# A change to a kernel

A Trainium2 kernel in raw Bass. Each change is traced through the code before it is run; then its result is given, and at the end why.

## The inputs

From the reference program:

~~~python
D_MODEL = 2048
BATCH = 1
SEQ = 256
DEPTH = 2
MIX_WIDTH = D_MODEL
HEAD_DIM = 128
ATTN_WIDTH = MIX_WIDTH // 2
N_HEADS = ATTN_WIDTH // HEAD_DIM
POOL_WIDTH = MIX_WIDTH - ATTN_WIDTH
POOL_WINDOWS = (2, 4, 8, 16)
N_POOL_GROUPS = len(POOL_WINDOWS)
POOL_GROUP = POOL_WIDTH // N_POOL_GROUPS
IN_WIDTH = 3 * ATTN_WIDTH + POOL_WIDTH
DILATED_CONFIGS = ((128, 1), (512, 4), (2048, 16))
Q_BLOCK = 64
ROPE_DIM = HEAD_DIM // 4
ROPE_THETA = 500000.0
D_FF = 4 * D_MODEL
EPS = 1e-6
NEG_BIG = -1e30
kernel_name = "hybrid_dilated_attn_multiscale_pool_encoder"
_drawn_inputs = setup_inputs
def setup_inputs(seed: int = 0) -> dict:
    key = jax.random.key(seed)
    ks = jax.random.split(key, 16)
    f32 = jnp.float32
    def gain(k, n):
        return 1.0 + 0.05 * jax.random.normal(k, (DEPTH, n), f32)
    x = jax.random.normal(ks[0], (BATCH, SEQ, D_MODEL), f32)
    positions = jnp.broadcast_to(jnp.arange(SEQ, dtype=jnp.int32), (BATCH, SEQ))
    return {
        "x": x,
        "positions": positions,
        "g_mix_pre": gain(ks[1], D_MODEL),
        "w_in": jax.random.normal(ks[2], (DEPTH, D_MODEL, IN_WIDTH), f32) * D_MODEL ** -0.5,
        "g_attn_out": gain(ks[3], ATTN_WIDTH),
        "w_pool": jax.random.normal(ks[4], (DEPTH, N_POOL_GROUPS, POOL_GROUP, POOL_GROUP), f32) * POOL_GROUP ** -0.5,
        "pool_scale": 1.0 + 0.1 * jax.random.normal(ks[5], (DEPTH, POOL_WIDTH), f32),
        "g_pool_out": gain(ks[6], POOL_WIDTH),
        "w_out": jax.random.normal(ks[7], (DEPTH, MIX_WIDTH, D_MODEL), f32) * MIX_WIDTH ** -0.5,
        "g_mix_post": gain(ks[8], D_MODEL),
        "g_ffn_pre": gain(ks[9], D_MODEL),
        "w_up": jax.random.normal(ks[10], (DEPTH, D_MODEL, D_FF), f32) * D_MODEL ** -0.5,
        "w_down": jax.random.normal(ks[11], (DEPTH, D_FF, D_MODEL), f32) * D_FF ** -0.5,
        "g_ffn_post": gain(ks[12], D_MODEL),
    }
def setup_inputs(seed=0):
    import zlib
    import numpy as np
    out = dict(_drawn_inputs(seed))
    spreads = {}
    factors = {}
    for name, (base, spread) in spreads.items():
        noise = np.random.default_rng([zlib.crc32(name.encode()), seed]).standard_normal(out[name].shape)
        drawn = base * np.exp(spread * noise) if base else spread * noise
        out[name] = __import__('jax').numpy.asarray(drawn.astype(out[name].dtype))
    for name, factor in factors.items():
        out[name] = (out[name] * factor).astype(out[name].dtype)
    return out
~~~

## The kernel

This version passes the check below. Parts that the changes do not touch are left out, as marked.

~~~python
import numpy as np
import concourse.bass as bass
from concourse import mybir
F32 = mybir.dt.float32
F32R = mybir.dt.float32r
I32 = mybir.dt.int32
ALU = mybir.AluOpType
ACT = mybir.ActivationFunctionType
AX = mybir.AxisListType
P = 128
D = 2048
SEQ = 256
DEPTH = 2
T = SEQ // P
HALF_W = D // 2
# ... lines 16 to 19 left out
ROPE = 32
# ... lines 21 to 23 left out
CH = 512
KT = D // P
PAIRS = 4
FF_GROUPS = D_FF // D
UNITS_A = 8
CHUNKS = D // CH
# ... lines 30 to 51 left out
G_MIX, G_FFN, G_ATTN, G_POOL, G_SCALE, G_LAYER = 0, 16, 32, 40, 48, 56
# ... lines 53 to 62 left out
RING = 2 * PAIRS
RAW = PAIRS
# ... lines 65 to 69 left out
def build(nc, x_in, positions, g_mix_pre, w_in, g_attn_out, w_pool, pool_scale, g_pool_out,
          w_out, g_mix_post, g_ffn_pre, w_up, w_down, g_ffn_post, out):
    top = [((nc.sbuf_base + 31) // 32) * 32]
    def region(nbytes):
        at = top[0]
# ... lines 75 to 77 left out
    def at(name, shape, dtype, offset):
        return nc.alloc_sbuf_tensor_at(name, shape, dtype, offset=offset)
# ... lines 80 to 82 left out
    raw = own("raw", [P, RAW, 2 * CH])
# ... lines 84 to 87 left out
    h_hi, h_lo = h_both[:, :, 0, :], h_both[:, :, 1, :]
# ... lines 89 to 99 left out
    u_sum = [at(f"u_sum{n}", [P, 2, wide_row], F32, r_u + 8 * wide_row * n) for n in range(2)]
    rstd_row = at("rstd_row", [P, SEQ], F32, r_u + 16 * wide_row)
    u_t = at("u_t", [P, 8, wide_row], F32, r_u + 16 * wide_row + 4 * SEQ)
    y_sq = at("y_sq", [P, 2, 2 * SEQ], F32, r_f + 4 * KT * SEQ)
    y_sum = at("y_sum", [P, 2 * SEQ], F32, r_f + 4 * KT * SEQ + 16 * SEQ)
    r_acc = region(4 * T * D)
    acc = at("acc", [P, T, D], F32, r_acc)
    pooled_t = at("pooled_t", [P, 2 * len(WINDOWS), SEQ], F32, r_acc)
    tmp_i = at("tmp_i", [P, T, SEQ], I32, r_acc + 4 * D)
    tmp = [at(f"tmp{n}", [P, T, SEQ], F32, r_acc + 4 * D + 2048 * (n + 1)) for n in range(3)]
    r_qkv = region(4 * 6 * T * CH)
# ... lines 111 to 116 stand in the diff
    xg = at("xg", [P, XG_SLOTS, CH], F32, r_xg)
    rope_tmp = at("rope_tmp", [P, 4, 4, 4, ROPE // 2], F32, r_xg)
    ident = own("ident", [P, P])
    bias = own("bias", [P, T, SEQ])
    over_count = own("over_count", [P, len(WINDOWS), SEQ])
    rows_mix = at("rows_mix", [2 * KT, P], F32, r_f)
    rows_others = at("rows_others", [5 * KT, P], F32, r_f + 4 * P)
    gains_d = own("gains_d", [P, 2, DEPTH + 1, KT])
    gains_half = own("gains_half", [P, 3, DEPTH + 1, KT // 2])
    gain = own("gain", [P, G_LAYER])
# ... lines 127 to 141 left out
    rt_i = own("rt_i", [P, T, ROPE // 2], I32)
    pos_f = own("pos_f", [P, T])
    freq = own("freq", [P, ROPE // 2])
    acc_pair = [nc.alloc_psum_tensor(f"acc_pair{t}", [P, 2, CH], F32) for t in range(T)]
    acc_bank = [pair[:, 0, :] for pair in acc_pair]
    s_bank = [pair[:, 1, :] for pair in acc_pair]
    t_bank = [nc.alloc_psum_tensor(f"t_bank{n}", [P, CH], F32) for n in range(2)]
    o_bank = nc.alloc_psum_tensor("o_bank", [P, CH], F32)
    ssa_bank = nc.alloc_psum_tensor("ssa_bank", [P, CH], F32)
    sem = nc.alloc_semaphore
# ... lines 152 to 159 stand in the diff
    hi_made, lo_made, w_used = sem("hi_made"), sem("lo_made"), sem("w_used")
    acc_done = sem("acc_done")
    acc_free = [sem(f"acc_free{t}") for t in range(T)]
    tb_done = [sem(f"tb_done{n}") for n in range(2)]
    tb_free = [sem(f"tb_free{n}") for n in range(2)]
    x_ready, xg_ready = sem("x_ready"), sem("xg_ready")
    st_hi, st_lo = sem("st_hi"), sem("st_lo")
    h_hi_made, h_lo_made = sem("h_hi_made"), sem("h_lo_made")
    sq_done, mean_ready, rstd_ready = sem("sq_done"), sem("mean_ready"), sem("rstd_ready")
    x_squared = sem("x_squared")
    post_ready, last_ready = sem("post_ready"), sem("last_ready")
    f_ready, fhi_made, flo_made = sem("f_ready"), sem("fhi_made"), sem("flo_made")
    setup_done, gains_turned, gains_ready, gain_ready = (sem("setup_done"), sem("gains_turned"),
                                                         sem("gains_ready"), sem("gain_ready"))
    ident_made, table_step, count_ready, bias_ready = (sem("ident_made"), sem("table_step"),
                                                      sem("count_ready"), sem("bias_ready"))
    angle_ready, rope_table_ready = sem("angle_ready"), sem("rope_table_ready")
    row_done, row_ready = sem("row_done"), sem("row_ready")
    u_step, pooled_ready, y_done = sem("u_step"), sem("pooled_ready"), sem("y_done")
    y_squared, y_hi_made, y_lo_made = sem("y_squared"), sem("y_hi_made"), sem("y_lo_made")
    y_summed, ssy_done = sem("y_summed"), sem("ssy_done")
    rope_step = sem("rope_step")
    s_done, score_ready, max_ready = sem("s_done"), sem("score_ready"), sem("max_ready")
    exp_done, rden_ready, prob_ready = sem("exp_done"), sem("rden_ready"), sem("prob_ready")
    o_done, o_squared, o_summed = sem("o_done"), sem("o_squared"), sem("o_summed")
    ssa_done = sem("ssa_done")
    def h_cols(t):
        return slice(t * P, (t + 1) * P)
    def c_cols(c):
        return slice(c * CH, (c + 1) * CH)
    ld = bass.ds
    def f_out(dst, u, t):
        return dst[:, ld(u * 4, 4), h_cols(t)]
    def f_part(dst, u, b):
        return dst[:, ld(u * 4 + 2 * b, 2), :]
    def h_pair(l, h, i):
        return 2 * (l * 16 + h * 8 + i)
    def result_stands(eng, t, result, hu):
        if t == 0:
            eng.wait_ge(acc_done, result + 1)
        else:
            eng.wait_ge(w_used, RING + PAIRS * hu + PAIRS)
    with nc.Block() as block:
# ... lines 203 to 211 stand in the diff
                                 src.rearrange("a (k p) c -> p (a k) c", p=P)
                                 ).then_inc(raw_loaded[p], 16)
            def load_unit(w, l, row, col, hu):
                load_half(w, l, row, col, hu)
                load_half(w, l, row + HALF_W, col, hu + 1)
            def load_post_row(g, l):
                src = g[ld(l, 1), :].to_broadcast([P, D])
                sp.dma_start(post_row[:, :], src).then_inc(post_row_loaded, 16)
            def load_group(l, g):
                hu = l * HU_LAYER + HU_F + g * HU_GROUP
                with sp.Fori(0, CHUNKS) as u:
# ... lines 223 to 230 stand in the diff
                sp.dma_start(rows_others[row:row + n, :], g.rearrange("l (k p) -> (l k) p", p=P)
                             ).then_inc(others_loaded, 16)
# ... lines 233 to 243 stand in the diff
                             w_pool[ld(l, 1)].rearrange("a g (c p) d -> p (a g c) d", p=P)
                             ).then_inc(pool_w_loaded, 16)
                load_unit(w_in, l, 0, 3 * HALF_W + CH, hu + 4)
                with sp.Fori(1, 6) as u:
                    load_unit(w_in, l, 0, u * CH, hu + 4 + u * 2)
                sp.wait_ge(post_ready, T_INIT + l * POST_LAYER)
                if l > 0:
                    sp.wait_ge(last_ready, l * LAST_LAYER)
                load_post_row(g_mix_post, l)
                with sp.Fori(0, CHUNKS) as c:
                    load_half(w_out, l, HALF_W, c * CH, hu + HU_B1 + c)
# ... lines 255 to 258 left out
                sp.wait_ge(post_ready, T_INIT + l * POST_LAYER + POST_LAYER // 2)
                sp.wait_ge(last_ready, l * LAST_LAYER + 1)
# ... lines 261 to 263 left out
            for t in range(T):
                for c in range(CHUNKS):
                    sp.wait_ge(x_ready, 16 * DEPTH + t * CHUNKS + c + 1)
                    sp.dma_start(out_rows[t][:, c_cols(c)], x[:, t, c_cols(c)]).then_inc(stored, 16)
            sp.wait_ge(stored, 16 * T * CHUNKS)
        @block.tensor
        def _(pe):
            def pair(t, p, hu, half, hi, lo, k0, bank, first, last, result):
                slot = half * PAIRS + p
                begin, end = first and p == 0, last and p == PAIRS - 1
                if begin:
                    pe.wait_ge(acc_free[t], result + 1)
                if t == 0:
                    pe.wait_ge(lo_made, hu * PAIRS + p + 1 + RAW)
                for k in range(2):
                    kt = k0 + 2 * p + k
                    xh, xl = hi[:, kt, h_cols(t)], lo[:, kt, h_cols(t)]
                    wh = w_hi[:, slot, c_cols(k)]
                    wl = w_lo[:, slot, c_cols(k)]
                    pe.matmul(bank[:, :], xh, wh, start=begin and k == 0, stop=False)
                    pe.matmul(bank[:, :], xh, wl, start=False, stop=False)
                    mm = pe.matmul(bank[:, :], xl, wh, start=False, stop=end and k == 1)
                if t == 1:
                    mm.then_inc(w_used, 1)
                elif end:
                    mm.then_inc(acc_done, 1)
            def unit(hu, result, hi, lo, before=None):
                for n in range(4):
                    t, half = n // 2, n % 2
                    for p in range(PAIRS):
                        if before is not None:
                            before(n, p)
                        pair(t, p, hu + half, half, hi, lo, 8 * half, acc_bank[t],
                             half == 0, half == 1, result)
            def turned_unit(hu, result, before=None):
                runs = (("high", (0, 1)), ("low", (0, 1, 2, 3)), ("high", (2, 3, 4, 5)),
                        ("low", (4, 5, 6, 7)), ("high", (6, 7)))
                for b in range(2):
                    pe.wait_ge(acc_free[b], result + 1)
                    reached = 0
                    for part, slots in runs:
                        for slot in slots:
                            half, p = slot // PAIRS, slot % PAIRS
                            again = slot < reached
                            if not again:
# ... lines 309 to 311 left out
                                if b == 0:
                                    pe.wait_ge(lo_made, (hu + half) * PAIRS + p + 1 + RAW)
                            for m in range(2):
                                for k in range(2):
                                    col = k * CH + (2 * b + m) * P
                                    x_both = h_both[:, 2 * slot + k, :, :]
                                    if part == "high":
                                        mm = pe.matmul(acc_pair[b][:, m, :],
# ... lines 320 to 323 left out
                                    else:
                                        mm = pe.matmul(acc_pair[b][:, m, 0:SEQ],
                                                       w_lo[:, slot, col:col + P],
                                                       x_both[:, 0, :], start=False, stop=False)
                            if b == 1 and again:
                                mm.then_inc(w_used, 1)
                    if b == 0:
                        mm.then_inc(acc_done, 1)
            def h_turns(l, h, which):
                for i in which:
                    t, c = i // CHUNKS, i % CHUNKS
                    pe.wait_ge(x_ready, l * 16 + 8 * h + i + 1)
                    if i >= 2:
                        pe.wait_ge(h_lo_made, h_pair(l, h, i - 1))
                    for j in range(4):
                        tr = pe.transpose(t_bank[i % 2][:, h_cols(j)],
                                          x[:, t, c * CH + j * P:c * CH + (j + 1) * P],
                                          ident[:, :])
                    tr.then_inc(tb_done[i % 2], 1)
            def h_first_unit(l, h):
                def before(n, p):
                    if (n, p) == (1, 2):
                        h_turns(l, h, (4, 5))
                    if (n, p) == (2, 1):
                        h_turns(l, h, (6, 7))
                    pe.wait_ge(h_lo_made, h_pair(l, h, 2 * n + p // 2) + p % 2 + 1)
                return before
# ... lines 351 to 379 stand in the diff
                        for t in range(T):
                            mm = pe.matmul(o_bank[:, h_cols(t)],
                                           rstd[:, COL_X1 + t:COL_X1 + t + 1].to_broadcast([P, P]),
                                           ident[:, :], start=True, stop=True)
                        mm.then_inc(row_done, 1)
                turned_unit(hu0 + 2, a0 + 1)
                turned_unit(hu0 + 4, a0 + 2, spread_rstd)
                with pe.Fori(3, 6) as u:
                    unit(hu0 + u * 2, a0 + u, h_hi, h_lo)
                def pool_out(g):
# ... lines 390 to 392 left out
                    for m in range(2):
                        for ct in range(2):
                            mm = pe.matmul(s_bank[g % 2][:, m * SEQ:(m + 1) * SEQ],
                                           w_pool_s[:, 2 * g + ct, m * P:(m + 1) * P],
                                           pooled_t[:, 2 * g + ct, :], start=ct == 0, stop=ct == 1)
                    mm.then_inc(y_done, 1)
                def sum_y():
                    pe.wait_ge(y_summed, l * 4 + 4)
                    for t in range(T):
                        for m in range(2):
                            mm = pe.matmul(ssa_bank[:, T + t:T + t + 1],
                                           y_sum[:, m * SEQ + t * P:m * SEQ + (t + 1) * P],
                                           ones[:, :], start=m == 0, stop=m == 1)
                    mm.then_inc(ssy_done, 1)
                def turn_qk(c):
                    if c == 0:
                        pe.wait_ge(rope_step, l * 12 + 12)
                    for e in range(2):
# ... lines 411 to 413 left out
                        for n, first_unit in enumerate((2, 4)):
                            for t in range(T):
                                tr = pe.transpose(
                                    t_bank[e][:, n * SEQ + t * P:n * SEQ + (t + 1) * P],
                                    proj[:, first_unit + h // 4, t, h_cols(h % 4)], ident[:, :])
                        tr.then_inc(tb_done[e], 1)
                def scores(c):
                    for e in range(2):
# ... lines 422 to 426 left out
                        for t in range(T):
                            mm = pe.matmul(s_bank[e][:, t * SEQ:(t + 1) * SEQ],
                                           qk_t[:, e, h_cols(t)], qk_t[:, e, SEQ:2 * SEQ],
                                           start=True, stop=True)
                        mm.then_inc(s_done, 1)
                def turn_probs(c):
                    for e in range(2):
                        pe.wait_ge(prob_ready, l * HEADS + 2 * c + e + 1)
                        pe.wait_ge(tb_free[e], l * 8 + 2 * c + 1)
                        for kt in range(T):
                            for t in range(T):
                                tr = pe.transpose(
                                    t_bank[e][:, kt * SEQ + t * P:kt * SEQ + (t + 1) * P],
                                    probs[:, e, t, h_cols(kt)], ident[:, :])
                        tr.then_inc(tb_done[e], 1)
                def mix_values(c):
# ... lines 443 to 448 left out
                    for e in range(2):
                        h = 2 * c + e
                        pe.wait_ge(tb_free[e], l * 8 + 2 * c + 2)
                        for kt in range(T):
                            mm = pe.matmul(o_bank[:, e * SEQ:(e + 1) * SEQ],
# ... lines 454 to 487 left out
                for c0 in range(0, CHUNKS, 2):
                    for t in range(T):
                        for c in (c0, c0 + 1):
                            for p in range(PAIRS):
# ... lines 492 to 498 left out
                                if (c, t, p) == (0, 0, 0):
                                    pe.wait_ge(o_summed, l * 4 + 4)
                                    for tt in range(T):
                                        for e in range(2):
                                            o = e * SEQ + tt * P
                                            mm = pe.matmul(ssa_bank[:, tt:tt + 1],
# ... lines 505 to 511 left out
                def turn_f(t):
                    pe.wait_ge(f_ready, l * 32 + t + 1)
                    for j in range(4):
                        tr = pe.transpose(t_bank[t][:, h_cols(j)], act_f[:, t, h_cols(j)],
                                          ident[:, :])
                    tr.then_inc(tb_done[t], 1)
                def group(g, first, last):
                    hu = hu0 + HU_F + g * HU_GROUP
                    r = a0 + ACC_F + g * (2 * CHUNKS)
                    if first:
                        h_before = h_first_unit(l, 1)
# ... lines 523 to 551 left out
        def _(act):
            def split_hi(hu, half, which=range(PAIRS)):
                for p in which:
                    act.wait_ge(raw_loaded[p], hu * 16 + 16)
                    act.wait_ge(w_used, hu * PAIRS + p + 1)
                    act.copy(w_hi[:, half * PAIRS + p, :], raw[:, p, :]).then_inc(hi_made, 1)
            def h_hi_pair(bank, g, dst):
                for n in range(2):
                    for j in (2 * n, 2 * n + 1):
                        hi = act.mul(dst[:, j, :], bank[:, h_cols(j)],
                                     gain[:, g + j:g + j + 1])
                    hi.then_inc(h_hi_made, 1)
            def stationary_hi(i, dst, slot, k):
                act.wait_ge(xg_ready, i + 1)
                act.copy(dst, xg[:, slot, :].rearrange("p (k n) -> p k n", k=k)).then_inc(st_hi, 1)
            def h_chunks(l, h, which):
                for i in which:
                    t, c = i // CHUNKS, i % CHUNKS
                    act.wait_ge(tb_done[i % 2], l * TB_LAYER + (0, TB_H2)[h] + i // 2 + 1)
                    h_hi_pair(t_bank[i % 2], (G_MIX, G_FFN)[h] + 4 * c,
                              h_hi[:, 4 * c:4 * c + 4, h_cols(t)])
# ... lines 573 to 579 stand in the diff
                                   accum_out=ss_x[:, t, c:c + 1]).then_inc(sq_done, 1)
            def activate(l, t):
                result_stands(act, t, l * ACC_LAYER + ACC_F, l * HU_LAYER + HU_F + 1)
                act.activation(act_f[:, t, :], acc_bank[t][:, :], ACT.Relu
                               ).then_inc(acc_free[t], 1)
                act.wait_ge(acc_free[t], 1 + l * ACC_LAYER + ACC_F + 1)
                act.activation(act_f[:, t, :], act_f[:, t, :], ACT.Square
                               ).then_inc(f_ready, 1)
            def h_first_unit(l, h, hu):
                split_hi(hu + 1, 1, (1, 2, 3))
                h_chunks(l, h, (4, 5))
                if h:
                    activate(l, 0)
                else:
                    h_squares(l, h, 0, (0, 1))
                h_chunks(l, h, (6, 7))
                if not h:
                    h_squares(l, h, 0, (2, 3))
            def take_proj(l, u, t):
                act.wait_ge(rstd_ready, T + l * RS_LAYER + RS_X1 + t + 1)
                result_stands(act, t, l * ACC_LAYER + u, l * HU_LAYER + u * 2 + 1)
                act.mul(proj_out(u, t), acc_bank[t][:, :], rstd[:, COL_X1 + t:COL_X1 + t + 1]
                        ).then_inc(acc_free[t], 1)
            def proj_out(u, t):
# ... lines 604 to 628 stand in the diff
                split_hi(hu0 + 3, 1)
                take_proj(l, 0, 1)
                split_hi(hu0 + 4, 0)
                split_hi(hu0 + 5, 1)
                act.wait_ge(row_done, l + 1)
                act.copy(rstd_row[:, :], o_bank[:, 0:SEQ]).then_inc(row_ready, 1)
                split_hi(hu0 + 6, 0)
                split_hi(hu0 + 7, 1)
                with act.Fori(3, 6) as u:
                    take_proj(l, u, 0)
# ... lines 639 to 647 left out
                def y_parts(g):
# ... lines 649 to 651 left out
                    for m in range(2):
                        col = G_SCALE + 2 * g + m
# ... lines 654 to 657 left out
                    for m in range(2):
                        col = G_POOL + 2 * g + m
# ... lines 660 to 670 left out
                def take_qk(c):
                    for e in range(2):
                        act.wait_ge(tb_done[e], l * TB_LAYER + TB_QK + 2 * c + 1)
                        act.copy(qk_t[:, e, :], t_bank[e][:, :]).then_inc(tb_free[e], 1)
# ... lines 675 to 689 left out
                def take_probs_t(c):
                    for e in range(2):
                        act.wait_ge(tb_done[e], l * TB_LAYER + TB_QK + 2 * c + 2)
# ... lines 693 to 800 left out
        def _(dve):
            def split_lo(hu, half, which=range(PAIRS)):
                for p in which:
                    dve.wait_ge(hi_made, hu * PAIRS + p + 1)
                    slot = half * PAIRS + p
                    dve.tensor_tensor(w_lo[:, slot, :], raw[:, p, :],
                                      w_hi[:, slot, :].bitcast(F32), ALU.subtract
                                      ).then_inc(lo_made, 1)
# ... lines 809 to 815 left out
            def mean(col, src):
                dve.tensor_scalar(src, src, 1.0 / D, EPS, ALU.mult, ALU.add,
                                  accum_out=mean_sq[:, col:col + 1]).then_inc(mean_ready, 1)
            def add_posts(l, h, which):
                for i in which:
                    t, c = i // CHUNKS, i % CHUNKS
                    col = (COL_POST2, COL_POST1)[h] + t
# ... lines 823 to 833 left out
                    dve.scalar_tensor_tensor(x[:, t, c_cols(c)], part,
                                             rstd[:, col:col + 1], x[:, t, c_cols(c)],
                                             ALU.mult, ALU.add).then_inc(x_ready, 1)
            def last_gain(l, h, t, result):
                c = CHUNKS - 1
                dve.wait_ge(post_row_loaded, l * 32 + 16 * (2 - h))
                dve.wait_ge(acc_free[t], 1 + result + 1)
                dve.tensor_tensor(xg[:, POST_SLOT[h, t, c], :], acc[:, t, c_cols(c)],
                                  post_row[:, c_cols(c)], ALU.mult).then_inc(last_ready, 1)
            def h_chunks(l, h, which):
                for i in which:
                    t, c = i // CHUNKS, i % CHUNKS
                    g = (G_MIX, G_FFN)[h] + 4 * c
                    for n in range(2):
                        dve.wait_ge(h_hi_made, h_pair(l, h, i) + 2)
                        for j in (2 * n, 2 * n + 1):
                            lo = dve.scalar_tensor_tensor(
                                h_lo[:, 4 * c + j, h_cols(t)], t_bank[i % 2][:, h_cols(j)],
                                gain[:, g + j:g + j + 1],
                                h_hi[:, 4 * c + j, h_cols(t)].bitcast(F32),
                                ALU.mult, ALU.subtract)
# ... lines 855 to 861 stand in the diff
                    dve.scalar_tensor_tensor(xg[:, c % 2, :], part, 1.0, part, ALU.mult, ALU.mult,
                                             accum_out=ss_x[:, 1, c:c + 1]).then_inc(x_squared, 1)
            def mean_x(l, h, t):
                if h or t == 0:
                    dve.wait_ge(sq_done, l * SQ_LAYER + (0, SQ_H2)[h] + 4 + 4 * t)
                else:
                    dve.wait_ge(x_squared, (l + 1) * CHUNKS)
                mean((COL_X1, COL_X2)[h] + t, ss_x[:, t, :])
            def h_first_unit(l, h, hu, late=True):
                if late and h:
                    split_lo(hu + 1, 1, (1,))
                    add_posts(l, h, (4, 5))
                elif late:
                    add_posts(l, h, (4,))
                    split_lo(hu + 1, 1, (1,))
                    h_chunks(l, h, (3,))
                    add_posts(l, h, (5,))
                split_lo(hu + 1, 1, (2, 3))
                if late:
                    add_posts(l, h, (6, 7))
                h_chunks(l, h, range(4, 8))
                if not h:
                    mean_x(l, h, 0)
            dve.sem_inc(lo_made, RAW)
            dve.memset(ones[:, :], 1.0).then_inc(ones_made, 1)
            dve.memset(rstd[:, :], 1.0).then_inc(setup_done, 1)
            dve.memset(gains_d[:, :, DEPTH, :], 0.0).then_inc(setup_done, 1)
            dve.memset(gains_half[:, :, DEPTH, :], 0.0).then_inc(setup_done, 1)
            dve.wait_ge(gains_turned, 1)
            dve.tensor_copy(gain[:, G_MIX:G_MIX + KT], s_bank[0][:, 0:KT]).then_inc(gain_ready, 1)
# ... lines 892 to 933 stand in the diff
                xg0 = l * XG_LAYER
# ... lines 935 to 945 stand in the diff
                    steps[0] += 1
                    ins.then_inc(u_step, 1)
                    dve.wait_ge(u_step, steps[0])
                def turned_u(pos, b):
                    g = 2 * (pos - 1) + b
                    result_stands(dve, b, a0 + pos, hu0 + 2 * pos + 1)
                    dve.tensor_reduce(u_t[:, 2 * g:2 * g + 2, EDGE:EDGE + SEQ],
                                      acc_pair[b][:, :, :].rearrange("p k (s n) -> p k n s", s=2),
                                      AX.X, ALU.add).then_inc(acc_free[b], 1)
                def pool_rows(g):
                    u = u_t[:, 2 * g:2 * g + 2, :]
                    inner = u[:, :, EDGE:EDGE + SEQ]
                    dve.wait_ge(acc_free[g % 2], 1 + a0 + 1 + g // 2 + 1)
# ... lines 959 to 961 left out
                    lo, hi, now = 0, wide_row, u
                    for n in range(g + 1):
                        near, far = ((1, 0), (1, 1), (2, 2), (4, 4))[n]
                        lo, hi = lo + near, hi - far
# ... lines 966 to 973 left out
                    dve.tensor_tensor(part, part, inner, ALU.subtract).then_inc(pooled_ready, 1)
# ... lines 975 to 992 left out
                for t in range(T):
                    dve.wait_ge(acc_free[t], 1 + a0 + 6)
# ... lines 995 to 1001 left out
                    for n, (a, b) in enumerate(((x1, cs), (x2, sn), (x2, cs), (x1, sn))):
                        dve.tensor_tensor(rope_tmp[:, n], a, b, ALU.mult).then_inc(rope_step, 1)
# ... lines 1004 to 1009 left out
                def y_rest(g):
                    dve.wait_ge(y_hi_made, l * 4 + g + 1)
                    for m in range(2):
                        col = G_POOL + 2 * g + m
                        lo = dve.scalar_tensor_tensor(
# ... lines 1015 to 1203 left out
        def _(pool):
# ... lines 1205 to 1208 left out
            def h_first_unit(l, h):
                root(l, (RS_X1, RS_X2)[h], (COL_X1, COL_X2)[h])
                root(l, (RS_X1, RS_X2)[h] + 1, (COL_X1, COL_X2)[h] + 1)
# ... lines 1212 to 1241 left out
            def rope_tables():
                ang, theta_c, r, turns, p1, p2 = (a[:, :, :] for a in rt)
                q = rt_i[:, :, :]
                half = ROPE // 2
# ... lines 1246 to 1313 left out
            def count_rows():
                for n, w in enumerate(WINDOWS):
                    h = w // 2
                    row = over_count[:, n, :]
# ... lines 1318 to 1369 left out
~~~

## The check

Each version is built for the chip and then run in the instruction-level simulator with its race detector on. The run must end, and the outputs must be finite and agree with the reference within bounds. A version can fail by a data race, a semaphore race, a deadlock, NaN or inf, wrong values, a read of memory that it has not written, or a refusal by the build. The simulator fills memory that was never written with NaN and refuses most reads of bytes that still belong to an earlier tile.

## Change 1, to the kernel above

~~~diff
--- before.py
+++ after.py
@@ -111,6 +111,7 @@
     assert r_qkv == r_acc + 4 * T * D
     proj = at("proj", [P, UNITS_A, T, CH], F32, r_acc + 4 * D)
     junk = at("junk", [P, CH], F32, r_qkv + 4 * T * CH)
+    h_f = at("h_f", [P, T, 4, P], F32, r_qkv + 8 * T * CH)
     act_f = at("act_f", [P, T, CH], F32, r_qkv)
     post_row = own("post_row", [P, D])
     r_xg = region(4 * XG_SLOTS * CH)
@@ -152,8 +153,9 @@
     gains_loaded, others_loaded, pos_loaded = (sem("gains_loaded"), sem("others_loaded"),
                                                sem("pos_loaded"))
     ones_made, warm_done = sem("ones_made"), sem("warm_done")
-    x_loaded = [sem(f"x_loaded{n}") for n in range(3)]
+    x_loaded = [sem(f"x_loaded{n}") for n in range(2 * CHUNKS)]
     raw_loaded = [sem(f"raw_loaded{p}") for p in range(RAW)]
+    raw_used, h_f_ready = sem("raw_used"), sem("h_f_ready")
     pool_w_loaded = sem("pool_w_loaded")
     post_row_loaded = sem("post_row_loaded")
     stored = sem("stored")
@@ -203,9 +205,11 @@
         @block.sync
         def _(sp):
             x_rows = x_in[0].rearrange("(t p) d -> t p d", p=P)
-            sp.dma_start(x[:, 0, 0:D // 2], x_rows[0][:, 0:D // 2]).then_inc(x_loaded[0], 16)
-            def load_half(w, l, row, col, hu):
-                for p in range(PAIRS):
+            def load_x(t, c):
+                sp.dma_start(x[:, t, c_cols(c)], x_rows[t][:, c_cols(c)]
+                             ).then_inc(x_loaded[t * CHUNKS + c], 16)
+            def load_half(w, l, row, col, hu, which=range(PAIRS)):
+                for p in which:
                     sp.wait_ge(lo_made, hu * PAIRS + p + 1)
                     src = w[ld(l, 1), ld(row + p * 2 * P, 2 * P), ld(col, CH)]
                     sp.dma_start(raw[:, p, :].rearrange("p (k c) -> p k c", k=2),
@@ -223,8 +227,19 @@
                     load_unit(w_up, l, 0, g * D + u * CH, hu + u * 2)
                 with sp.Fori(0, CHUNKS) as c:
                     load_unit(w_down, l, g * D, c * CH, hu + 2 * CHUNKS + c * 2)
-            load_half(w_in, 0, 0, 0, 0)
-            sp.dma_start(x[:, 1, :], x_rows[1]).then_inc(x_loaded[2], 16)
+            load_x(0, 0)
+            load_half(w_in, 0, 0, 0, 0, (0,))
+            load_x(1, 0)
+            load_half(w_in, 0, 0, 0, 0, (1,))
+            load_x(0, 1)
+            load_half(w_in, 0, 0, 0, 0, (2,))
+            load_x(1, 1)
+            load_half(w_in, 0, 0, 0, 0, (3,))
+            for c in (2, 3):
+                for t in range(T):
+                    load_x(t, c)
+            sp.wait_ge(raw_used, 1)
+            load_half(w_in, 0, HALF_W, 0, 1, (0, 1))
             row = 0
             for g in (g_ffn_pre, g_attn_out, g_pool_out, pool_scale):
                 n = DEPTH * g.shape[1] // P
@@ -233,11 +248,11 @@
                 row += n
             sp.dma_start(pos_i[:, :], positions[0].rearrange("(t p) -> p t", p=P),
                          allow_slow_non_contiguous=True).then_inc(pos_loaded, 16)
+            load_half(w_in, 0, HALF_W, 0, 1, (2, 3))
             for l in range(DEPTH):
                 hu = l * HU_LAYER
                 if l > 0:
-                    load_half(w_in, l, 0, 0, hu)
-                load_half(w_in, l, HALF_W, 0, hu + 1)
+                    load_unit(w_in, l, 0, 0, hu)
                 load_unit(w_in, l, 0, 3 * HALF_W, hu + 2)
                 sp.wait_ge(acc_done, l * ACC_LAYER + 1)
                 sp.dma_start(w_pool_s[:, :, :],
@@ -351,29 +366,68 @@
             pe.sem_inc(w_used, RING)
             for n in range(2):
                 pe.sem_inc(acc_free[n], 1)
+            def idle_turns(n):
+                for j in range(n):
+                    pe.transpose(o_bank[:, h_cols(j % 4)], ident[:, :], ident[:, :])
             pe.wait_ge(ident_made, 2)
+            idle_turns(10)
             pe.wait_ge(gains_loaded, 16)
             pe.transpose(s_bank[0][:, 0:2 * KT], rows_mix[:, :], ident[0:2 * KT, 0:2 * KT]
                          ).then_inc(gains_turned, 1)
-            h_turns(0, 0, (0, 1))
+            def x_turn(t, c):
+                pe.wait_ge(x_loaded[t * CHUNKS + c], 16)
+                if c == 1:
+                    pe.wait_ge(h_f_ready, t + 1)
+                elif c > 1:
+                    pe.wait_ge(h_lo_made, 2 * (2 * (c - 1) + t) + 2)
+                for j in range(4):
+                    tr = pe.transpose(t_bank[t][:, h_cols(j)],
+                                      x[:, t, c * CH + j * P:c * CH + (j + 1) * P], ident[:, :])
+                tr.then_inc(tb_done[t], 1)
             def others_turn():
                 pe.wait_ge(others_loaded, 16 * 4)
                 pe.transpose(s_bank[1][:, 0:5 * KT], rows_others[:, :], ident[0:5 * KT, 0:5 * KT]
                              ).then_inc(gains_turned, 1)
+            def first_slot(t, k):
+                mm = pe.matmul(acc_bank[t][:, :], h_f[:, t, k, :], raw[:, 0, c_cols(k)],
+                               start=k == 0, stop=False)
+                if (t, k) == (1, 1):
+                    mm.then_inc(raw_used, 1)
+            def first_pair(t, s):
+                half, p = s // PAIRS, s % PAIRS
+                pe.wait_ge(h_lo_made, 2 * (2 * (s // 2) + t) + s % 2 + 1)
+                pair(t, p, half, half, h_hi, h_lo, 8 * half, acc_bank[t], False, s == RING - 1, 0)
+            x_turn(0, 0)
+            idle_turns(6)
+            for t in range(T):
+                pe.wait_ge(acc_free[t], 1)
+            pe.wait_ge(raw_loaded[0], 16)
+            pe.wait_ge(h_f_ready, 1)
+            first_slot(0, 0)
+            x_turn(1, 0)
+            first_slot(0, 1)
+            pe.wait_ge(h_f_ready, 2)
+            first_slot(1, 0)
+            first_slot(1, 1)
+            pe.sem_inc(w_used, 1)
+            first_pair(0, 1)
+            x_turn(0, 1)
+            first_pair(1, 1)
+            x_turn(1, 1)
+            for c in range(1, CHUNKS):
+                if c == 3:
+                    others_turn()
+                for t in range(T):
+                    first_pair(t, 2 * c)
+                    first_pair(t, 2 * c + 1)
+                    if c < CHUNKS - 1:
+                        x_turn(t, c + 1)
             for l in range(DEPTH):
                 hu0 = l * HU_LAYER
                 a0 = l * ACC_LAYER
                 xg0 = XG_SLOTS + l * XG_LAYER
-                h_before = h_first_unit(l, 0)
-                def first_before(n, p):
-                    if (n, p) in ((0, 1), (0, 2)):
-                        if l < 1:
-                            h_turns(0, 0, (p + 1,))
-                    if (n, p) == (1, 3):
-                        if l < 1:
-                            others_turn()
-                    h_before(n, p)
-                unit(hu0, a0, h_hi, h_lo, first_before)
+                if l > 0:
+                    unit(hu0, a0, h_hi, h_lo, h_first_unit(l, 0))
                 def spread_rstd(n, p):
                     if (n, p) == (0, 2):
                         pe.wait_ge(rstd_ready, T + l * RS_LAYER + RS_X1 + T)
@@ -573,7 +627,10 @@
             def h_squares(l, h, t, which=range(CHUNKS)):
                 for c in which:
                     i = t * CHUNKS + c
-                    act.wait_ge(x_ready, l * 16 + 8 * h + i + 1)
+                    if l or h:
+                        act.wait_ge(x_ready, l * 16 + 8 * h + i + 1)
+                    else:
+                        act.wait_ge(x_loaded[i], 16)
                     if h or i:
                         act.wait_ge(sq_done, l * SQ_LAYER + (0, SQ_H2)[h] + i)
                     act.activation(junk[:, :], x[:, t, c_cols(c)], ACT.Square,
@@ -604,25 +661,42 @@
                 if isinstance(u, int):
                     return proj[:, max(u, 2), t, :]
                 return proj[:, ld(u, 1), t, :].rearrange("p a c -> p (a c)")
-            x_rows = x_in[0].rearrange("(t p) d -> t p d", p=P)
+            def h_first(t):
+                act.wait_ge(h_f_ready, t + 1)
+                act.copy(h_hi[:, 0:4, h_cols(t)], h_f[:, t, :, :]).then_inc(h_hi_made, 2)
+            def h_chunk(t, c):
+                act.wait_ge(tb_done[t], c + 1)
+                h_hi_pair(t_bank[t], G_MIX + 4 * c, h_hi[:, 4 * c:4 * c + 4, h_cols(t)])
             act.dma_start(rows_mix[:, :], g_mix_pre.rearrange("l (k p) -> (l k) p", p=P)
                           ).then_inc(gains_loaded, 16)
-            act.dma_start(x[:, 0, D // 2:], x_rows[0][:, D // 2:]).then_inc(x_loaded[1], 16)
             act.wait_ge(ones_made, 1)
             act.copy(warm[:, :], ones[:, :]).then_inc(warm_done, 1)
+            act.sem_inc(hi_made, 1)
+            h_first(0)
+            split_hi(0, 0, (1,))
+            h_first(1)
+            split_hi(0, 0, (2,))
             act.wait_ge(gain_ready, 1)
-            h_chunks(0, 0, (0,))
-            split_hi(0, 0, (0,))
-            h_chunks(0, 0, (1,))
-            split_hi(0, 0, (1, 2, 3))
-            h_chunks(0, 0, (2,))
+            h_chunk(0, 1)
+            split_hi(0, 0, (3,))
+            h_chunk(1, 1)
+            h_squares(0, 0, 0, (0,))
             split_hi(1, 1, (0,))
-            h_chunks(0, 0, (3,))
+            h_chunk(0, 2)
+            split_hi(1, 1, (1,))
+            h_chunk(1, 2)
+            h_squares(0, 0, 0, (1, 2))
+            split_hi(1, 1, (2,))
+            h_chunk(0, 3)
+            split_hi(1, 1, (3,))
+            h_chunk(1, 3)
+            h_squares(0, 0, 0, (3,))
             for l in range(DEPTH):
                 hu0 = l * HU_LAYER
                 a0 = l * ACC_LAYER
                 xg0 = l * XG_LAYER
-                h_first_unit(l, 0, hu0)
+                if l > 0:
+                    h_first_unit(l, 0, hu0)
                 split_hi(hu0 + 2, 0, (0, 1))
                 take_proj(l, 0, 0)
                 split_hi(hu0 + 2, 0, (2, 3))
@@ -855,7 +929,10 @@
                         lo.then_inc(h_lo_made, 1)
             def squares(l, which):
                 for c in which:
-                    dve.wait_ge(x_ready, l * 16 + CHUNKS + c + 1)
+                    if l:
+                        dve.wait_ge(x_ready, l * 16 + CHUNKS + c + 1)
+                    else:
+                        dve.wait_ge(x_loaded[CHUNKS + c], 16)
                     if l or c > 1:
                         dve.wait_ge(x_squared, l * CHUNKS + c - 1)
                     part = x[:, 1, c_cols(c)]
@@ -892,42 +969,75 @@
             dve.tensor_copy(gains_d[:, 0, 0:DEPTH, :],
                             s_bank[0][:, 0:2 * KT].rearrange("p (l k) -> p l k", l=DEPTH)
                             ).then_inc(gains_ready, 1)
-            dve.wait_ge(x_loaded[0], 16)
-            dve.sem_inc(x_ready, 2)
             dve.wait_ge(gain_ready, 1)
-            dve.wait_ge(x_loaded[1], 16)
-            dve.sem_inc(x_ready, 2)
-            h_chunks(0, 0, (0,))
-            split_lo(0, 0, (0,))
-            h_chunks(0, 0, (1,))
-            split_lo(0, 0, (1, 2, 3))
-            h_chunks(0, 0, (2,))
+            def h_first(t):
+                dve.wait_ge(tb_done[t], 1)
+                dve.tensor_tensor(h_f[:, t, :, :],
+                                  t_bank[t][:, :].rearrange("p (k n) -> p k n", k=4),
+                                  gain[:, G_MIX:G_MIX + 4, None].to_broadcast([P, 4, P]), ALU.mult
+                                  ).then_inc(h_f_ready, 1)
+            def h_first_lo(t):
+                dve.wait_ge(h_hi_made, 2 * t + 2)
+                dve.tensor_tensor(h_lo[:, 0:4, h_cols(t)], h_f[:, t, :, :],
+                                  h_hi[:, 0:4, h_cols(t)].bitcast(F32), ALU.subtract
+                                  ).then_inc(h_lo_made, 2)
+            def h_chunk(t, c):
+                for n in range(2):
+                    dve.wait_ge(h_hi_made, 2 * (2 * c + t) + 2)
+                    for j in (2 * n, 2 * n + 1):
+                        g = G_MIX + 4 * c + j
+                        lo = dve.scalar_tensor_tensor(
+                            h_lo[:, 4 * c + j, h_cols(t)], t_bank[t][:, h_cols(j)],
+                            gain[:, g:g + 1], h_hi[:, 4 * c + j, h_cols(t)].bitcast(F32),
+                            ALU.mult, ALU.subtract)
+                    lo.then_inc(h_lo_made, 1)
+            h_first(0)
+            dve.sem_inc(lo_made, 1)
+            h_first_lo(0)
+            h_first(1)
+            split_lo(0, 0, (1,))
+            h_first_lo(1)
+            split_lo(0, 0, (2,))
+            h_chunk(0, 1)
+            split_lo(0, 0, (3,))
+            h_chunk(1, 1)
+            squares(0, (0,))
             split_lo(1, 1, (0,))
-            h_chunks(0, 0, (3,))
+            h_chunk(0, 2)
             split_lo(1, 1, (1,))
-            dve.wait_ge(x_loaded[2], 16)
-            dve.sem_inc(x_ready, 4)
-            h_first_unit(0, 0, 0, False)
-            dve.wait_ge(gains_turned, 2)
-            half = KT // 2
-            for at_col, n, src in ((G_FFN, KT, 0), (G_ATTN, half, 2 * KT)):
-                dve.tensor_copy(gain[:, at_col:at_col + n], s_bank[1][:, src:src + n]
-                                ).then_inc(gain_ready, 1)
-            dve.tensor_copy(gains_d[:, 1, 0:DEPTH, :],
-                            s_bank[1][:, 0:2 * KT].rearrange("p (l k) -> p l k", l=DEPTH)
-                            ).then_inc(gains_ready, 1)
-            def half_rows(n):
-                return s_bank[1][:, (2 + n) * KT:(3 + n) * KT].rearrange("p (l k) -> p l k", l=DEPTH)
-            for n in (0, 2):
-                dve.tensor_copy(gains_half[:, n, 0:DEPTH, :], half_rows(n)).then_inc(gains_ready, 1)
-            dve.wait_ge(gains_ready, 4)
-            dve.tensor_tensor(gains_half[:, 1, 0:DEPTH, :], half_rows(1),
-                              gains_half[:, 2, 0:DEPTH, :], ALU.mult).then_inc(gains_ready, 1)
-            dve.wait_ge(gains_ready, 5)
-            dve.tensor_copy(gain[:, G_POOL:G_LAYER].rearrange("p (y k) -> p y k", y=2),
-                            gains_half[:, 1:3, 0, :]).then_inc(gain_ready, 1)
-            dve.wait_ge(gain_ready, 4)
-            dve.wait_ge(setup_done, 3)
+            h_chunk(1, 2)
+            squares(0, (1, 2))
+            split_lo(1, 1, (2,))
+            h_chunk(0, 3)
+            split_lo(1, 1, (3,))
+            h_chunk(1, 3)
+            squares(0, (3,))
+            mean_x(0, 0, 0)
+            mean_x(0, 0, 1)
+            for n in range(2 * CHUNKS):
+                dve.wait_ge(x_loaded[n], 16)
+            dve.sem_inc(x_ready, 2 * CHUNKS)
+            def other_gains():
+                dve.wait_ge(gains_turned, 2)
+                half = KT // 2
+                for at_col, n, src in ((G_FFN, KT, 0), (G_ATTN, half, 2 * KT)):
+                    dve.tensor_copy(gain[:, at_col:at_col + n], s_bank[1][:, src:src + n]
+                                    ).then_inc(gain_ready, 1)
+                dve.tensor_copy(gains_d[:, 1, 0:DEPTH, :],
+                                s_bank[1][:, 0:2 * KT].rearrange("p (l k) -> p l k", l=DEPTH)
+                                ).then_inc(gains_ready, 1)
+                def half_rows(n):
+                    return s_bank[1][:, (2 + n) * KT:(3 + n) * KT].rearrange("p (l k) -> p l k", l=DEPTH)
+                for n in (0, 2):
+                    dve.tensor_copy(gains_half[:, n, 0:DEPTH, :], half_rows(n)).then_inc(gains_ready, 1)
+                dve.wait_ge(gains_ready, 4)
+                dve.tensor_tensor(gains_half[:, 1, 0:DEPTH, :], half_rows(1),
+                                  gains_half[:, 2, 0:DEPTH, :], ALU.mult).then_inc(gains_ready, 1)
+                dve.wait_ge(gains_ready, 5)
+                dve.tensor_copy(gain[:, G_POOL:G_LAYER].rearrange("p (y k) -> p y k", y=2),
+                                gains_half[:, 1:3, 0, :]).then_inc(gain_ready, 1)
+                dve.wait_ge(gain_ready, 4)
+                dve.wait_ge(setup_done, 3)
             for l in range(DEPTH):
                 hu0 = l * HU_LAYER
                 a0 = l * ACC_LAYER
@@ -935,11 +1045,16 @@
                 if l > 0:
                     h_first_unit(l, 0, hu0)
                 split_lo(hu0 + 2, 0)
-                squares(l, (0, 1))
+                if l > 0:
+                    squares(l, (0, 1))
+                else:
+                    other_gains()
                 split_lo(hu0 + 3, 1, (0,))
-                squares(l, (2, 3))
+                if l > 0:
+                    squares(l, (2, 3))
                 split_lo(hu0 + 3, 1, (1,))
-                mean_x(l, 0, 1)
+                if l > 0:
+                    mean_x(l, 0, 1)
                 split_lo(hu0 + 3, 1, (2, 3))
                 steps = [l * 20]
                 def u_do(ins):
~~~

### Trace

1. Hunks in order.
 - `h_f`: new F32 [128,2,4,128] tile at r_qkv+8192.
 - Semaphores: `x_loaded` grows from 3 to 8; `raw_used` and `h_f_ready` are new.
 - SP: x arrives in 8 chunk DMAs mixed with the halves of hu=0. Half hu=1 is issued as p=(0,1), then (2,3), behind `raw_used`.
 - PE: `idle_turns` write `o_bank`; `x_turn`, `first_slot` and `first_pair` replace the first unit in layer 0.
 - ACT and DVE: `h_first`, `h_chunk` and squares are interleaved. Split slot 0 of hu=0 becomes `sem_inc`. `other_gains` moves inside the loop.

2. Bytes of `h_f`. It takes 2·4·128·4 = 4096 bytes, r_qkv+8192 to +12288. `junk` is +4096 to +6144, and `act_f` is +0 to +4096. `proj` starts at r_acc+8192 with 4096 per unit, so `h_f` lies on unit 4. The `tmp` tiles end at r_acc+16384 = r_qkv. Unit 4 is first written by ACT in `take_proj` with u=4, after `acc_done` of later units, whose matmuls wait on `lo_made` and follow every `h_f` reader: PE in order, DVE `h_first_lo` before the later `split_lo`, ACT `h_first` before the later `split_hi`, whose `hi_made` DVE `split_lo` waits for. The region exists already, so space does not grow.

3. x loads. `x_loaded[t*CHUNKS + c]` gets 16 once each. PE `x_turn` waits for its own, ACT squares wait for `x_loaded[i]` (i=0..3, t=0), and DVE squares wait for `x_loaded[CHUNKS + c]`. DVE waits for all eight before `sem_inc(x_ready, 8)`, the old total 2+2+4.

4. Can slot raw[0] be overwritten early? hu=1, p=0 needs `lo_made` 5, and DVE gives 4+1 by `sem_inc` without having read raw[0]. The real reader is PE: `first_slot` reads `raw[:, 0, c_cols(k)]`. SP first does `sp.wait_ge(raw_used, 1)`, attached to the (1,1) matmul, the last of four; the tensor-engine page of the Trainium skill says matmuls complete in program order. The overwrite follows all reads. PE waits `raw_loaded[0]` 16, and the second increment to 32 can only come after that wait.

5. Split counts. `hi_made`: ACT `sem_inc` 1, then p=1 gives 2, matching DVE's wait 2. `lo_made`: 4, 5, then 6 (p=1), 7, 8, then hu=1: 9..12. `first_pair(0,1)` waits 0+1+1+4=6; s=4 waits 4+0+1+4=9; s=7 waits 12. SP p=1 of hu=1 waits 6, p=2 waits 7, p=3 waits 8: all reachable.

6. `w_used`: 8, then `sem_inc` 1, then seven t=1 pairs, giving 16. `result_stands` for t=1 asks 8+4+4=16. The sequencer increment may run before `first_slot` completes, but it only frees w_hi/w_lo slot 0, which nothing in hu=0 read. Slot 1 is freed at 10 by `first_pair(1,1)`, attached to its matmul. `acc_done` comes from s=7, t=0, where `end` is true: one increment, as before.

7. h counts. `h_hi_made`: 2, 4 from `h_first`, then two per chunk up to 16. DVE's `h_chunk(t,c)` waits 2(2c+t)+2: 6 for (0,1), 16 for (1,3). `h_lo_made` follows the same order. PE s=1: waits 2 (t=0), 4 (t=1); s=2: 5, 7; s=7, t=1: 2(6+1)+1+1=16. Each matches the k tiles 2s and 2s+1.

8. t_bank reuse. `x_turn(t,1)` waits `h_f_ready` t+1; the only reader of chunk 0 is DVE `h_first(t)`. Chunk 2 of t=0 waits `h_lo_made` 6, by which time ACT and DVE have both read chunk 1. ACT and DVE never read one bank together, since DVE waits for both hi pairs. `tb_done` ends at 4 per bank, as with the old i%2 scheme.

9. Deadlock walk. `x_turn(0,0)` → DVE `h_first(0)` → ACT `h_first(0)` → DVE lo(0). PE runs `first_slot(0,0)`, then `x_turn(1,0)` before waiting `h_f_ready` 2, so DVE `h_first(1)` proceeds. ACT `split_hi(1,1,(0,))` needs `raw_loaded[0]` 32, after `raw_used`, which precedes PE's need for 9. A middle trip: DVE `h_chunk(0,2)` needs `x_turn(0,2)`, issued after s=2,3 of t=0, needing `lo_made` 8 and `h_lo_made` 6, both earlier on DVE. The last: `others_turn` waits 64 on loads behind hu=1 p=1, which needs only `lo_made` 6. Layer-0 means wait `sq_done` 4 and `x_squared` 4, each fed by code with no wait on a later DVE step. No cycle appears.

10. Accumulation. `first_slot` has start at k=0 on `acc_bank[t]`, and `first_pair` passes first=False, so no second start clears the bits. `x_turn` and the idle turns write other banks. Both operands of `first_slot` are plain fp32 (`h_f` is F32; `split_lo` subtracts a bitcast F32 from `raw`), 512 columns in one bank. The product uses k tiles 0 and 1, exactly slot 0. `o_bank` junk is rewritten with start=True by `spread_rstd` before ACT reads it.

11. Does the moved `other_gains` lose its bank? It reads s_bank[1], the second half of acc_pair[1], and now follows `split_lo(hu0 + 2, 0)`. `turned_unit(hu0 + 2…)` writes acc_pair[1] only at b=1. Before that, b=0 runs all eight slots, waiting `lo_made` for hu=3, p=0..3. Those increments follow `other_gains` on DVE, whose queue is FIFO. The overwrite is ordered. b=0 touches acc_pair[0] only, and its s_bank[0] readers ran long before. Counts: `gains_ready` 1+1+2=4 then 5; `gain_ready` 1+2+1=4.

12. Squares on DVE write xg slots c%2; c=2 waits `x_squared` 1, c=3 waits 2. `h_first`'s operands are [P,4,P] with one PSUM input, legal on DVE. `then_inc(..., 2)` on an engine instruction is unusual: the Trainium skill's overview lists compute increments of 1, without stating a refusal. The name `half` is now local to `other_gains`; a later use would be in lines left out.

13. Weighing: no ordering hole, wrong count or cycle was found. The riskiest access is PE's direct read of raw[0] against the hu=1 reload, closed by `sp.wait_ge(raw_used, 1)`; next is s_bank[1], closed by the hu=3 waits in b=0. Residual doubt lies in the increment of 2 and unseen lines. The forecast is a pass.

Verdict before the run: it passes the check (chance of passing: 85 in 100).

### Result

The version passed the check. It also gave the right result on a Trainium2 chip.

## Why change 1 passed

A near version failed with a data race:

~~~text
PsumBankConflict: PSUM bank conflict (core 0): DVE READ(t_bank0) and the earlier Activation READ(t_bank0) both use PSUM bank 4, partitions 0-31, and nothing orders them: the earlier instruction is Activation instruction #10 and engine DVE is only synchronized with Activation instructions through #8.
Prior Instruction I-7777 : ACT Activation out=[dt.float32r@h_both_53_set+3584:[[8192, 128], [1, 128]]] in=[dt.float32@t_bank0_set+384:[[512, 128], [1, 128]], 0, dt.float32@gain_88_set+7:[[56, 128], [1, 1]], 0] func=ActivationFunctionType.Identity  update:S[h_hi_made]++1
[cut]
~~~

From that version to this one:

~~~diff
--- before.py
+++ after.py
@@ -984,5 +984,5 @@
             def h_chunk(t, c):
                 for n in range(2):
-                    dve.wait_ge(h_hi_made, 2 * (2 * c + t) + n + 1)
+                    dve.wait_ge(h_hi_made, 2 * (2 * c + t) + 2)
                     for j in (2 * n, 2 * n + 1):
                         g = G_MIX + 4 * c + j
~~~

The new `h_chunk(t, c)` makes ACT and DVE both read `t_bank[t]`, so it is the easiest place to break. ACT's `h_hi_pair` raises `h_hi_made` once per two tiles. DVE waits `dve.wait_ge(h_hi_made, 2 * (2 * c + t) + 2)` before both halves, so ACT has finished the bank first.

The near version waited for `+ n + 1`. For t=0, c=1 the count is 4 after both `h_first` copies, 5 after tiles j=0 and 1, and 6 after j=2 and 3. With n=0 DVE went on at 5, while ACT could still be reading the second pair. The message fits: `t_bank0_set+384` is j=3 and `gain_88_set+7` is column 4·1+3. DVE was synchronized only through ACT instruction #8, likely j=1, and #10 is the j=3 read. The DVE instruction is likely one of the n=0 subtractions.

The rule is in the message and on the PSUM page: two engines may not access one bank and quadrant at once, even when both read different columns. ACT's next turn at that bank waits for `tb_done`, which `x_turn` raises only after the `h_lo_made` wait.

The reload of `raw[:, 0, :]` is held by `sp.wait_ge(raw_used, 1)`. A version without that line was not run.

The trace in hindsight. The forecast was right. Step 8 decided the place that the near version broke: "DVE waits for both hi pairs". Steps 4 and 11 closed the other real risks, raw slot 0 and `s_bank[1]`.

Recounted: `h_hi_made` waits of 6 and 16, `lo_made` 6, 9 and 12, `w_used` 8+1+7=16, `gains_ready` 4 then 5.

The result settles step 12's doubts: `.then_inc(h_hi_made, 2)` and `.then_inc(h_lo_made, 2)` are accepted, and `half` inside `other_gains` breaks nothing in the lines left out.

To carry over. When a change lets two engines read one PSUM bank in halves, check that the second engine waits for the first one's last read of the whole bank, not just for the half it needs; read against read collides too.
